# A change to a kernel

A Trainium2 kernel in Tile. Each change is traced through the code before it is run; then its result is given, and at the end why.

## The inputs

From the reference program:

~~~python
D_MODEL = 1024
BATCH = 1
SEQ = 1024
DEPTH = 1
GLA_HEADS = 4
GLA_DK = 128
GLA_DV = 128
GLA_RANK = 16
GLA_TAU = 16.0
GLA_CHUNK = 16
DIL_PATTERNS = ((128, 1), (512, 4), (2048, 16))
DIL_GROUPS = 3
DIL_HEADS = 4
DIL_DH = 128
DIL_BLOCK = 128
N_GROUPS = 4
EXPERTS_PER_GROUP = 8
N_EXPERTS = N_GROUPS * EXPERTS_PER_GROUP
TOP_K = 2
D_EXPERT = 512
MOE_BLOCK = 128
EPS = 1e-6
GLA_QK_W = GLA_HEADS * GLA_DK
GLA_V_W = GLA_HEADS * GLA_DV
DIL_W = DIL_HEADS * DIL_DH
SPLIT_SIZES = (GLA_QK_W, GLA_QK_W, GLA_V_W, GLA_V_W, GLA_RANK) + (DIL_W,) * (3 * DIL_GROUPS)
IN_COLS = sum(SPLIT_SIZES)
SPLIT_POINTS = tuple(int(v) for v in np.cumsum(SPLIT_SIZES)[:-1])
ALIBI_SLOPES = tuple(2.0 ** (-8.0 * (i + 1) / (DIL_GROUPS * DIL_HEADS)) for i in range(DIL_GROUPS * DIL_HEADS))
kernel_name = 'hybrid_gla_dilated_attn_hier_moe'
_drawn_inputs = setup_inputs
def setup_inputs(seed: int = 0) -> dict:
    key = jax.random.key(seed)
    ks = jax.random.split(key, 22)
    def nrm(k, shape, scale):
        return scale * jax.random.normal(k, shape, jnp.float32)
    L = DEPTH
    return {
        'x': nrm(ks[0], (BATCH, SEQ, D_MODEL), 1.0),
        'norm1_g': 1.0 + nrm(ks[1], (L, D_MODEL), 0.02),
        'w_in': nrm(ks[2], (L, D_MODEL, IN_COLS), D_MODEL ** -0.5),
        'w_gla_a2': nrm(ks[3], (L, GLA_RANK, GLA_QK_W), GLA_RANK ** -0.5),
        'b_gla_a': nrm(ks[4], (L, GLA_QK_W), 0.1),
        'gla_out_norm_g': 1.0 + nrm(ks[5], (L, GLA_DV), 0.02),
        'dil_q_norm_g': 1.0 + nrm(ks[6], (L, DIL_GROUPS, DIL_DH), 0.02),
        'dil_k_norm_g': 1.0 + nrm(ks[7], (L, DIL_GROUPS, DIL_DH), 0.02),
        'w_proj_gla': nrm(ks[8], (L, GLA_V_W, D_MODEL), GLA_V_W ** -0.5),
        'w_proj_attn': nrm(ks[9], (L, DIL_W, D_MODEL), DIL_W ** -0.5),
        'w_branch_gate': nrm(ks[10], (L, D_MODEL, 2 * D_MODEL), D_MODEL ** -0.5),
        'b_branch_gate': nrm(ks[11], (L, 2 * D_MODEL), 0.01),
        'w_out': nrm(ks[12], (L, D_MODEL, D_MODEL), D_MODEL ** -0.5),
        'norm2_g': 1.0 + nrm(ks[13], (L, D_MODEL), 0.02),
        'w_router_group': nrm(ks[14], (L, D_MODEL, N_GROUPS), D_MODEL ** -0.5),
        'b_router_group': nrm(ks[15], (L, N_GROUPS), 0.01),
        'w_router_expert': nrm(ks[16], (L, D_MODEL, N_EXPERTS), D_MODEL ** -0.5),
        'b_router_expert': nrm(ks[17], (L, N_EXPERTS), 0.01),
        'w_gate': nrm(ks[18], (L, N_EXPERTS, D_MODEL, D_EXPERT), D_MODEL ** -0.5),
        'w_up': nrm(ks[19], (L, N_EXPERTS, D_MODEL, D_EXPERT), D_MODEL ** -0.5),
        'w_down': nrm(ks[20], (L, N_EXPERTS, D_EXPERT, D_MODEL), D_EXPERT ** -0.5),
    }
def setup_inputs(seed=0):
    import zlib
    import numpy as np
    out = dict(_drawn_inputs(seed))
    spreads = {}
    factors = {'gla_out_norm_g': 3.207,
     'dil_q_norm_g': 5.934,
     'dil_k_norm_g': 8.0,
     'b_branch_gate': 8.0,
     'b_router_group': 63.505,
     'b_router_expert': 4.882,
     'norm2_g': 2.74}
    for name, (base, spread) in spreads.items():
        noise = np.random.default_rng([zlib.crc32(name.encode()), seed]).standard_normal(out[name].shape)
        drawn = base * np.exp(spread * noise) if base else spread * noise
        out[name] = jnp.asarray(drawn.astype(out[name].dtype))
    for name, factor in factors.items():
        out[name] = (out[name] * factor).astype(out[name].dtype)
    return out
~~~

## The kernel

This version passes the check below. Parts that the changes do not touch are left out, as marked.

~~~python
import math
from contextlib import ExitStack
import numpy as np
import concourse.bass as bass
import concourse.tile as tile
from concourse import mybir
F32 = mybir.dt.float32
F32R = mybir.dt.float32r
BF16 = mybir.dt.bfloat16
I32 = mybir.dt.int32
U32 = mybir.dt.uint32
U8 = mybir.dt.uint8
AF = mybir.ActivationFunctionType
OP = mybir.AluOpType
AX = mybir.AxisListType
PSUM = bass.MemoryType.PSUM
S = 1024
D = 1024
KT = 8
H = 4
NT = 8
NE = 32
DE = 512
EPS = 1e-6
SLOPES = [2.0 ** (-8.0 * (i + 1) / 12) for i in range(12)]
DILATION = (1, 4, 16)
NEG = -1.0e30
def _consts():
    r = np.arange(128)
    ident = np.eye(128, dtype=np.float32)
    cum = (r[:, None] <= r[None, :]).astype(np.float32) / 16.0
    mean = np.full((128, 128), 1.0 / 128, np.float32)
    before = (r[:, None] < r[None, :]).astype(np.float32)
    mats = np.concatenate([ident, cum, mean, before, np.ones((128, 128), np.float32)], axis=1)
    bias = np.zeros((3, 128, 4, 256), np.float32)
    for g in range(3):
        if g < 2:
            dist = r[:, None] + 128 - np.arange(256)[None, :]
            ok = (dist >= 0) & (dist <= 128)
        else:
            dist = np.zeros((128, 256), np.int64)
            dist[:, 128:] = (r // 2)[:, None] - (r // 2)[None, :]
            ok = np.zeros((128, 256), bool)
            ok[:, 128:] = ((r % 2)[:, None] == (r % 2)[None, :]) & (dist[:, 128:] >= 0)
        for h in range(4):
            b = -np.float32(SLOPES[4 * g + h]) * (DILATION[g] * dist).astype(np.float32)
            bias[g, :, h, :] = np.where(ok, b, np.float32(NEG))
    slots = np.zeros((NE * S, 2), np.float32)
    slots[:, 0] = S + np.arange(NE * S) % 128
    return {"c_mats": mats, "c_bias": bias, "c_slots": slots}
def _layout(inp):
    a = {k: np.asarray(v)[0] if np.asarray(v).ndim and k != "x" else np.asarray(v) for k, v in inp.items()}
    out = {}
    out["x"] = np.asarray(inp["x"])[0]
    w = a["w_in"].reshape(KT, 128, -1)
    def units(cols, n):
        u = w[:, :, cols].reshape(n, KT // n, 128, -1).transpose(0, 2, 1, 3)
        return u.reshape(n, 128, -1)
# ... lines 59 to 79 left out
    wa = a["w_proj_attn"].reshape(4, 128, 8, 128).transpose(2, 1, 0, 3).reshape(8, 128, 512)
    pair = lambda u, c: np.concatenate([u[c], u[c + 1]], axis=1)
    lst = [pair(wg, c) for c in range(0, 8, 2)]
    for c in range(8):
        lst += [wb[c], wb[8 + c]]
        if c % 2 == 0:
            lst.append(pair(wa, c))
    wo = a["w_out"].reshape(4, 2, 128, 2, 512).transpose(3, 0, 2, 1, 4).reshape(8, 128, 1024)
    out["w_mix"] = np.stack(lst + list(wo))
    out["g1"] = a["norm1_g"][None]
    out["g2"] = a["norm2_g"][None]
# ... lines 91 to 93 left out
    out.update(_consts())
    return {k: np.ascontiguousarray(v) for k, v in out.items()}
class Weights:
    def __init__(self, nc, raw, parts, src):
        self.nc, self.raw, self.parts, self.src = nc, raw, parts, list(src)
        self.ready = []
    def fetch(self, n):
        nc = self.nc
        for _ in range(min(n, len(self.src))):
            src = self.src.pop(0)
            raw = self.raw.tile([128, 1024], F32, name="w_raw")
            nc.sync.dma_start(raw if len(src.shape) == 2 else raw.rearrange("p (k c) -> p k c", k=src.shape[1]), src)
            hi = self.parts.tile([128, 1024], F32R, name="w_hi")
            lo = self.parts.tile([128, 1024], F32R, name="w_lo")
            nc.scalar.copy(hi, raw)
            nc.vector.tensor_tensor(lo, raw, hi[:].bitcast(F32), op=OP.subtract)
            self.ready.append((hi, lo))
    def take(self, n):
        got, self.ready = self.ready[:n], self.ready[n:]
        return got
def kernel_body(tc, out, x, w_in, w_alr, w_a2, gains, b_gate, w_mix, g1, g2, w_r, b_r, w_gate, w_up, w_down,
                c_mats, c_bias, c_slots, dbg=None, upto=9):
    nc = tc.nc
    dbg = dbg or {}
    es = ExitStack()
    consts = es.enter_context(tc.tile_pool(name="consts", bufs=1))
    dram = es.enter_context(tc.tile_pool(name="dram", bufs=1, space=bass.MemoryType.DRAM))
    ps_acc = es.enter_context(tc.tile_pool(name="ps_acc", bufs=3, space=PSUM))
    ps_tp = es.enter_context(tc.tile_pool(name="ps_tp", bufs=2, space=PSUM))
    ps_mm = es.enter_context(tc.tile_pool(name="ps_mm", bufs=3, space=PSUM))
    def acc():
        return ps_acc.tile([128, 512], F32, name="acc")
    def tp():
        return ps_tp.tile([128, 512], F32, name="tp")
    def mm():
        return ps_mm.tile([128, 512], F32, name="mm")
    nc.scalar.preload_act_table_set("natural_log_exp_and_others")
    mats = consts.tile([128, 640], F32, name="mats")
    nc.scalar.dma_start(mats, c_mats)
    ident, cum, mean = mats[:, 0:128], mats[:, 128:256], mats[:, 256:384]
    before, ones = mats[:, 384:512], mats[:, 512:640]
    gcol = consts.tile([128, 7], F32, name="gcol")
    nc.scalar.dma_start(gcol, gains)
    qg = consts.tile([128, 3], F32, name="qg")
    nc.vector.tensor_scalar(qg, gcol[:, 1:4], 128.0 ** -0.5, None, op0=OP.mult)
    eps = consts.tile([128, 1], F32, name="eps")
    nc.vector.memset(eps, EPS)
    bgate = consts.tile([128, 16], F32, name="bgate")
    nc.scalar.dma_start(bgate, b_gate)
    def mm3(ps, a, b, first, last):
        (ah, al), (bh, bl) = a, b
        nc.tensor.matmul(ps, ah, bh, start=first, stop=False)
        nc.tensor.matmul(ps, ah, bl, start=False, stop=False)
        nc.tensor.matmul(ps, al, bh, start=False, stop=last)
    og_dram = dram.tile([128, 4, S], F32, name="og_dram")
    oa_dram = dram.tile([3, 128, NT, 512], F32, name="oa_dram")
    sr_dram = dram.tile([3, 64, 128], F32, name="sr_dram")
    st_dram = dram.tile([3, 8, S], F32, name="st_dram")
    f_dram = dram.tile([3, H, S], F32, name="f_dram")
    yg_dram = dram.tile([KT, 128, S], F32, name="yg_dram")
    h2_dram = dram.tile([S, D], F32, name="h2_dram")
    slots_dram = dram.tile([NE * S, 2], F32, name="slots_dram")
    zt_dram = dram.tile([KT, 128, S], F32, name="zt_dram")
    ph = ExitStack()
    strip = ph.enter_context(tc.tile_pool(name="strip", bufs=2))
    raw = ph.enter_context(tc.tile_pool(name="raw", bufs=3))
    parts = ph.enter_context(tc.tile_pool(name="parts", bufs=5))
    stats = ph.enter_context(tc.tile_pool(name="stats", bufs=1))
    small = ph.enter_context(tc.tile_pool(name="small", bufs=2))
    experts = []
    for e in range(NE):
        for w in (w_gate, w_up):
            v = w[e].rearrange("(p k) c -> p k c", k=KT)
            experts += [v[:, 2 * u:2 * u + 2] for u in range(4)]
        v = w_down[e].rearrange("(p k) c -> p k c", k=4)
        experts += [v[:, k] for k in range(4)]
    W = Weights(nc, raw, parts, [w_in[i] for i in range(52)] + [w_mix[i] for i in range(32)] + experts)
    hT2 = [(strip.tile([128, 4, S], F32R, name="s_hi"), strip.tile([128, 4, S], F32R, name="s_lo")) for _ in range(2)]
    hT = [(hT2[k // 4][0][:, k % 4], hT2[k // 4][1][:, k % 4]) for k in range(KT)]
    a2 = ExitStack()
    kv = a2.enter_context(tc.tile_pool(name="kv", bufs=9))
    work = a2.enter_context(tc.tile_pool(name="work", bufs=2))
    g1b = work.tile([128, D], F32, name="w4k", bufs=5)
    nc.gpsimd.dma_start(g1b, bass.AP(tensor=g1.tensor, offset=g1.offset, ap=[[0, 128], [1, D]]))
    xn = []
    for n in range(NT):
        xt = work.tile([128, D], F32, name="w4k", bufs=5)
        nc.sync.dma_start(xt, x[128 * n:128 * n + 128])
        if n == 1:
            W.fetch(4)
        sq = work.tile([128, D], F32, name="w4k", bufs=5)
        ss = small.tile([128, 1], F32, name="ss")
        nc.scalar.activation(sq, xt, AF.Square, accum_out=ss)
        rs = small.tile([128, 1], F32, name="rs")
# ... lines 188 to 190 left out
        for q in range(2):
            pt = tp()
            for j in range(4):
                k = 4 * q + j
                nc.tensor.transpose(pt[:, 128 * j:128 * j + 128], xt[:, 128 * k:128 * k + 128], ident)
            hi = hT2[q][0][:, :, 128 * n:128 * n + 128]
            pv = pt.rearrange("p (k t) -> p k t", k=4)
            nc.scalar.copy(hi, pv)
            nc.vector.tensor_tensor(hT2[q][1][:, :, 128 * n:128 * n + 128], pv, hi.bitcast(F32), op=OP.subtract)
    def tokens(ap, g, i):
        if g == 0:
            return ap[:, 128 * i:128 * i + 128]
        if g == 1:
            d, b = divmod(i, 2)
            return ap[:, 512 * b + d:512 * b + 512:4]
        return ap[:, i::8]
    def project(g, i, units, act=None):
        act = act or hT
        ps = acc()
        for k in range(KT):
            hi, lo = units[k // 2]
            j = 512 * (k % 2)
            mm3(ps, (tokens(act[k][0], g, i), tokens(act[k][1], g, i)), (hi[:, j:j + 512], lo[:, j:j + 512]), k == 0, k == KT - 1)
        return ps
    def columns(units, hf, act=None):
        act = act or hT
        ps = acc()
        cols = slice(512 * hf, 512 * hf + 512)
        for k, (hi, lo) in enumerate(units):
            mm3(ps, (hi, lo), (act[k][0][:, cols], act[k][1][:, cols]), k == 0, k == len(units) - 1)
        return ps
    def split(hi, lo, src):
        nc.scalar.copy(hi, src)
        nc.vector.tensor_tensor(lo, src, hi.bitcast(F32), op=OP.subtract)
    def cut(unit, j, n):
        return [(unit[0][:, 128 * (j + k):128 * (j + k) + 128], unit[1][:, 128 * (j + k):128 * (j + k) + 128]) for k in range(n)]
    def t2k(shape=(128, 512), dt=F32):
        return work.tile(list(shape), dt, name="t2k", bufs=10)
    def w4k(shape=(128, 1024), dt=F32):
        return work.tile(list(shape), dt, name="w4k", bufs=5)
    def normed(ps, gain, name):
        sq = work.tile([128, 512], F32, name="t2k", bufs=10)
        nc.scalar.activation(sq, ps, AF.Square)
        ss = small.tile([128, 4], F32, name="ss4")
        nc.vector.tensor_reduce(ss, sq.rearrange("p (h e) -> p h e", h=4), axis=AX.X, op=OP.add)
        rs = small.tile([128, 4], F32, name="rs4")
        nc.scalar.activation(rs, ss, AF.Ln, bias=eps, scale=1.0 / 128)
        nc.scalar.activation(rs, rs, AF.Exp, scale=-0.5)
        nn = work.tile([128, 512], F32, name="t2k", bufs=10)
        nc.vector.tensor_tensor(nn.rearrange("p (h e) -> p h e", h=4), ps.rearrange("p (h e) -> p h e", h=4),
                                rs[:, :, None].to_broadcast([128, 4, 128]), op=OP.mult)
        pt = tp()
        for h in range(4):
            nc.tensor.transpose(pt[:, 128 * h:128 * h + 128], nn[:, 128 * h:128 * h + 128], ident)
        res = (kv.tile([128, 512], F32, name=name, bufs=9) if name != "qT" else work.tile([128, 512], F32, name="t2k", bufs=10))
        nc.scalar.activation(res, pt, AF.Copy, scale=gain)
        return res
    def attention(g):
        bias = work.tile([128, 4, 256], F32, name="w4k", bufs=5)
        nc.sync.dma_start(bias, c_bias[g])
        sd = stats.tile([128, NT, 2, 4], F32, name="sd", bufs=2)
        uk = W.take(4)
        W.fetch(4)
        kT = [normed(project(g, i, uk), gcol[:, 4 + g:5 + g], "kT") for i in range(NT)]
        uv = W.take(4)
        W.fetch(4)
        v = []
        for i in range(NT):
            ps = project(g, i, uv)
            vt = kv.tile([128, 512], F32, name="v", bufs=9)
            nc.scalar.copy(vt, ps)
            v.append(vt)
        uq = W.take(4)
        W.fetch(4)
        for i in range(NT):
            qT = normed(project(g, i, uq), qg[:, g:g + 1], "qT")
            first = (g == 0 and i == 0) or (g == 1 and i % 2 == 0) or g == 2
            keys = [i] if first else [i - 1, i]
            n = 128 * len(keys)
            s = work.tile([128, 4, n], F32, name="w4k", bufs=5)
            mx, den = sd[:, i, 0], sd[:, i, 1]
            for hh in range(2):
                ps = mm().rearrange("p (h k) -> p h k", h=2)
                for h2 in range(2):
                    h = 2 * hh + h2
                    for c, j in enumerate(keys):
                        nc.tensor.matmul(ps[:, h2, 128 * c:128 * c + 128], qT[:, 128 * h:128 * h + 128],
                                         kT[j][:, 128 * h:128 * h + 128], start=True, stop=True)
                nc.vector.tensor_tensor(s[:, 2 * hh:2 * hh + 2], ps[:, :, :n], bias[:, 2 * hh:2 * hh + 2, 256 - n:], op=OP.add)
            nc.vector.tensor_reduce(mx, s, axis=AX.X, op=OP.max)
            nm = small.tile([128, 4], F32, name="nm")
# ... lines 282 to 286 left out
            for c, j in enumerate(keys):
# ... lines 288 to 290 left out
                pT = work.tile([128, 512], F32, name="t2k", bufs=10)
# ... lines 292 to 300 left out
            ot = work.tile([128, 512], F32, name="t2k", bufs=10)
            nc.vector.tensor_copy(ot, po)
            nc.sync.dma_start(oa_dram[g, :, i], ot)
        pt = tp()
        nc.tensor.transpose(pt[:64, 0:128], sd.rearrange("p i s h -> p (i s h)"), ident)
        sT = work.tile([64, 128], F32, name="sT", bufs=1)
# ... lines 307 to 310 left out
        else:
            nc.sync.dma_start(sr_dram[g], sT)
            sr = work.tile([8, NT, 128], F32, name="w4k", bufs=5)
            nc.sync.dma_start(sr, sr_dram[g].rearrange("(i c) r -> c i r", i=NT))
            sn = work.tile([8, S], F32, name="w4k", bufs=5)
# ... lines 316 to 318 left out
    wr = raw.tile([128, 1024], F32, name="w_raw")[:, 0:128]
# ... lines 320 to 324 left out
    aT = work.tile([32, S], F32, name="w4k", bufs=5)
    nc.vector.memset(aT, 1.0)
    a2b = work.tile([17, 512], F32, name="t2k", bufs=10)
    nc.sync.dma_start(a2b, w_a2)
    for hf in range(2):
        ps = acc()
        for k in range(KT):
            c = slice(512 * hf, 512 * hf + 512)
            mm3(ps[:16], (wa_h[:, 16 * k:16 * k + 16], wa_l[:, 16 * k:16 * k + 16]), (hT[k][0][:, c], hT[k][1][:, c]),
                k == 0, k == KT - 1)
        nc.vector.tensor_copy(aT[:16, 512 * hf:512 * hf + 512], ps[:16])
    uv = W.take(4)
    W.fetch(4)
    la, v = [], []
    for b in range(NT):
        ps = mm()
        nc.tensor.matmul(ps, tokens(aT[:17], 0, b), a2b, start=True, stop=True)
        t = work.tile([128, 512], F32, name="t2k", bufs=10)
        nc.scalar.activation(t, ps, AF.Abs)
        nc.scalar.activation(t, t, AF.Exp, scale=-1.0)
        nc.scalar.activation(t, t, AF.Ln, bias=1.0)
        lt = kv.tile([128, 512], F32, name="kT", bufs=9)
        nc.vector.scalar_tensor_tensor(lt, ps, 0.0, t, op0=OP.min, op1=OP.subtract)
        la.append(lt)
    for b in range(NT):
        ps = project(0, b, uv)
        vt = kv.tile([128, 512], F32, name="v", bufs=9)
        nc.scalar.copy(vt, ps)
        v.append(vt)
    att = []
    for j in range(3):
        t = consts.tile([128, 128], F32, name=f"att{j}")
        nc.vector.memset(t, 0.0)
        att.append(t)
    for h in range(H):
        uw = W.take(2)
        W.fetch(2 if h < H - 1 else 4)
        qk = []
        for c in range(2):
            t = work.tile([128, S], F32, name="w4k", bufs=5)
            for hf in range(2):
                ps = acc()
                cols = slice(512 * hf, 512 * hf + 512)
                for k in range(KT):
                    j = 256 * (k % 4) + 128 * c
                    hi, lo = uw[k // 4]
                    mm3(ps, (hi[:, j:j + 128], lo[:, j:j + 128]), (hT[k][0][:, cols], hT[k][1][:, cols]), k == 0, k == KT - 1)
                nc.scalar.activation(t[:, cols], ps, AF.Copy, scale=128.0 ** -0.5 if c == 0 else 1.0)
            qk.append(t)
        qT, kT = qk
        og = work.tile([128, S], F32, name="w4k", bufs=5)
        state = None
        for b4 in range(2):
# ... lines 378 to 381 left out
            B = work.tile([128, 512], F32, name="t2k", bufs=10)
            nc.vector.tensor_copy(B, pb)
            qi = work.tile([128, 512], F32, name="t2k", bufs=10)
            nc.scalar.activation(qi, B, AF.Exp)
            dec = small.tile([128, 4], F32, name="dec")
# ... lines 387 to 389 left out
            qt = work.tile([128, 512], F32, name="t2k", bufs=10)
# ... lines 391 to 394 left out
            ke = work.tile([128, 512], F32, name="t2k", bufs=10)
# ... lines 396 to 400 left out
            for j in range(4):
# ... lines 402 to 404 left out
                ek = work.tile([128, 4, 128], F32, name="t2k", bufs=10)
# ... lines 406 to 418 left out
                if b < NT - 1:
                    pk = mm()
                    nc.tensor.transpose(pk[:, 0:128], ke[:, t], ident)
                    kr = work.tile([128, 128], F32, name="kr", bufs=2)
                    nc.scalar.copy(kr, pk[:, 0:128])
                    nc.tensor.matmul(pk[:, 128:256], kr, v[b][:, hd], start=True, stop=True)
                    new = work.tile([128, 128], F32, name="state", bufs=3)
# ... lines 426 to 430 left out
            sq = work.tile([128, 512], F32, name="t2k", bufs=10)
# ... lines 432 to 434 left out
            rs = work.tile([128, 512], F32, name="t2k", bufs=10)
# ... lines 436 to 445 left out
    for h in range(H):
        unit = W.take(1)[0]
        W.fetch(1)
        og = w4k()
        nc.sync.dma_start(og, og_dram[:, h])
        for hf in range(2):
            ps = columns(cut(unit, 0, KT), hf)
            t = t2k()
            nc.scalar.activation(t, ps, AF.Sigmoid)
            nc.vector.tensor_tensor(t, t, ps, op=OP.mult)
            nc.vector.tensor_tensor(t, t, og[:, 512 * hf:512 * hf + 512], op=OP.mult)
            hi = kv.tile([128, 512], F32R, name="kT", bufs=9)
            lo = kv.tile([128, 512], F32R, name="v", bufs=9)
            split(hi[:], lo[:], t)
            ogs.append((hi, lo))
    sd = stats.tile([128, 3, 2, 32], F32, name="sdc")
    for g in range(3):
        for j in range(2):
            nc.sync.dma_start(sd[:, g, j], st_dram[g, 4 * j:4 * j + 4].rearrange("h (c t) -> (h c) t", t=32))
    fac = stats.tile([128, 3, 32], F32, name="fac")
    mx = stats.tile([128, 32], F32, name="mxc")
    tmp = stats.tile([128, 3, 32], F32, name="tmpc")
    nc.vector.tensor_tensor(mx, sd[:, 0, 0], sd[:, 1, 0], op=OP.max)
    nc.vector.tensor_tensor(mx, mx, sd[:, 2, 0], op=OP.max)
    nc.vector.tensor_tensor(fac, sd[:, :, 0], mx[:, None, :].to_broadcast([128, 3, 32]), op=OP.subtract)
    nc.scalar.activation(fac, fac, AF.Exp)
    nc.vector.tensor_tensor(tmp, fac, sd[:, :, 1], op=OP.mult)
# ... lines 473 to 483 left out
        for hf in range(2):
# ... lines 485 to 490 left out
    for h in range(H):
        for hf in range(2):
            o = []
            for g in range(3):
                src = oa_dram[g, :, :, 128 * h:128 * h + 128]
                src = (src[:, 4 * hf:4 * hf + 4], src[:, hf::2], src[:, :, 64 * hf:64 * hf + 64])[g]
                ot, ft = t2k(), t2k()
                nc.sync.dma_start(ot.rearrange("p (i r) -> p i r", i=src.shape[1]), src)
                f = f_dram[g, h:h + 1, 512 * hf:512 * hf + 512]
                nc.sync.dma_start(ft, bass.AP(tensor=f.tensor, offset=f.offset, ap=[[0, 128], [1, 512]]))
                n = (1, 4, 8)[g]
                nc.vector.tensor_tensor(ft.rearrange("p (r i) -> p r i", i=n), ot.rearrange("p (i r) -> p r i", i=n),
                                        ft.rearrange("p (r i) -> p r i", i=n), op=OP.mult)
                o.append(ft)
            nc.vector.tensor_tensor(o[0], o[0], o[1], op=OP.add)
            nc.vector.tensor_tensor(o[0], o[0], o[2], op=OP.add)
            hi = kv.tile([128, 512], F32R, name="kT", bufs=9)
            lo = kv.tile([128, 512], F32R, name="v", bufs=9)
            split(hi[:], lo[:], o[0])
            oas.append((hi, lo))
    for c in range(KT):
        ug, ua = W.take(2)
        W.fetch(2)
        if c % 2 == 0:
            up = W.take(1)[0]
            W.fetch(1)
        yt, zt = w4k(), w4k()
        nc.sync.dma_start(yt, yg_dram[c])
        for hf in range(2):
            cols = slice(512 * hf, 512 * hf + 512)
            sg, sa = t2k(), t2k()
            nc.scalar.activation(sg, columns(cut(ug, 0, KT), hf), AF.Sigmoid, bias=bgate[:, c:c + 1])
            last_sig = nc.scalar.activation(sa, columns(cut(ua, 0, KT), hf), AF.Sigmoid, bias=bgate[:, 8 + c:9 + c])
            ps = acc()
            for h, (hi, lo) in enumerate(cut(up, 4 * (c % 2), H)):
                mm3(ps, (hi, lo), oas[2 * h + hf], h == 0, h == H - 1)
            nc.vector.tensor_tensor(sg, sg, yt[:, cols], op=OP.mult)
            nc.vector.tensor_tensor(sa, sa, ps, op=OP.mult)
            nc.vector.tensor_tensor(zt[:, cols], sg, sa, op=OP.add)
        nc.sync.dma_start(zt_dram[c], zt)
    if "zt" in dbg:
        nc.sync.dma_start(dbg["zt"], zt_dram)
    pre = nc.scalar.preload_act_table_set("natural_log_exp_and_others")
    tc.add_manual_dep(pre.ins, last_sig.ins.name,
                      mybir.DependencyInfo(mybir.DependencyClass.NoSync, mybir.DependencyReason.DATA), reason="table order")
    zT = []
    for q in range(2):
        hi, lo = strip.tile([128, 4, S], F32R, name="s_hi"), strip.tile([128, 4, S], F32R, name="s_lo")
        for j in range(4):
            zr = raw.tile([128, 1024], F32, name="w_raw")
            nc.sync.dma_start(zr, zt_dram[4 * q + j])
            split(hi[:, j], lo[:, j], zr)
            zT.append((hi[:, j], lo[:, j]))
    nc.sync.dma_start(slots_dram, c_slots)
    zero = w4k()
    nc.gpsimd.memset(zero, 0.0)
    nc.gpsimd.dma_start(out[S:S + 128], zero)
    g2b = w4k()
    nc.gpsimd.dma_start(g2b, bass.AP(tensor=g2.tensor, offset=g2.offset, ap=[[0, 128], [1, D]]))
    wr_s = stats.tile([128, KT * 36], F32, name="wr_s")
    nc.gpsimd.dma_start(wr_s, w_r)
    br_s = stats.tile([128, 36], F32, name="br_s")
    nc.gpsimd.dma_start(br_s, bass.AP(tensor=b_r.tensor, offset=b_r.offset, ap=[[0, 128], [1, 36]]))
    i32 = stats.tile([128, NE], F32, name="i32")
    nc.gpsimd.iota(i32, pattern=[[1, NE]], base=0, channel_multiplier=0, allow_small_or_imprecise_dtypes=True)
    tok = stats.tile([128, NT], F32, name="tok")
    nc.gpsimd.iota(tok, pattern=[[128, NT]], base=0, channel_multiplier=1, allow_small_or_imprecise_dtypes=True)
    csum = stats.tile([128, NE], F32, name="csum", bufs=2)
    nc.vector.memset(csum, 0.0)
    x2 = []
    ssq = stats.tile([128, 2, NT], F32, name="ssq")
    def residual(n, hf, units):
        cols = slice(512 * hf, 512 * hf + 512)
        xt = t2k()
        nc.sync.dma_start(xt, x[128 * n:128 * n + 128, cols])
        ps = project(0, n, units, zT)
        t = kv.tile([128, 512], F32, name=("kT", "v")[hf], bufs=9)
        nc.vector.tensor_tensor(t, ps, xt, op=OP.add)
        nc.sync.dma_start(out[128 * n:128 * n + 128, cols], t)
        sq = t2k()
        nc.scalar.activation(sq, t, AF.Square, accum_out=ssq[:, hf, n:n + 1])
        return t
    units = W.take(4)
    W.fetch(4)
    for n in range(NT):
        x2.append(residual(n, 0, units))
    units = W.take(4)
    W.fetch(4)
    scatters = []
    for n in range(NT):
        x2b = residual(n, 1, units)
        rs = small.tile([128, 1], F32, name="rs")
        nc.vector.tensor_tensor(rs, ssq[:, 0, n:n + 1], ssq[:, 1, n:n + 1], op=OP.add)
        nc.scalar.activation(rs, rs, AF.Ln, bias=eps, scale=1.0 / D)
        nc.scalar.activation(rs, rs, AF.Exp, scale=-0.5)
        h2 = w4k()
        for hf, t in enumerate((x2[n], x2b)):
            cols = slice(512 * hf, 512 * hf + 512)
            nc.vector.scalar_tensor_tensor(h2.rearrange("t (k p) -> t p k", k=KT)[:, 64 * hf:64 * hf + 64],
                                           t.rearrange("t (p k) -> t p k", k=KT), rs,
                                           g2b[:, cols].rearrange("t (p k) -> t p k", k=KT), op0=OP.mult, op1=OP.mult)
        nc.sync.dma_start(h2_dram[128 * n:128 * n + 128], h2)
        h2T = w4k()
        for q in range(2):
            pt = tp()
            for j in range(4):
                k = 4 * q + j
                nc.tensor.transpose(pt[:, 128 * j:128 * j + 128], h2[:, 128 * k:128 * k + 128], ident)
            nc.scalar.copy(h2T[:, 512 * q:512 * q + 512], pt)
        pl = mm()
        for k in range(KT):
            nc.tensor.matmul(pl[:, 0:36], h2T[:, 128 * k:128 * k + 128], wr_s[:, 36 * k:36 * k + 36], start=k == 0, stop=k == KT - 1)
        lg = small.tile([128, 40], F32, name="lg")
        nc.vector.memset(lg[:, 4:8], NEG)
        nc.vector.tensor_tensor(lg[:, 0:4], pl[:, 0:4], br_s[:, 0:4], op=OP.add)
        nc.vector.tensor_tensor(lg[:, 8:40], pl[:, 4:36], br_s[:, 4:36], op=OP.add)
        top = small.tile([128, 8], F32, name="top")
        idx = small.tile([128, 8], U32, name="idx")
        nc.vector.max(top, lg[:, 0:8])
        nc.vector.max_index(idx, top, lg[:, 0:8])
        gs = small.tile([128, 1], F32, name="gs")
        nc.vector.tensor_copy(gs, idx[:, 0:1])
        ng = small.tile([128, 1], F32, name="ng")
        nc.vector.tensor_scalar(ng, top[:, 0:1], -1.0, None, op0=OP.mult)
        ge = small.tile([128, 4], F32, name="ge")
        gp = small.tile([128, 1], F32, name="gp")
        nc.scalar.activation(ge, lg[:, 0:4], AF.Exp, bias=ng, accum_out=gp)
        nc.vector.reciprocal(gp, gp)
        pen = small.tile([128, 4], F32, name="pen")
        nc.vector.tensor_scalar(pen, i32[:, 0:4], gs, NEG, op0=OP.not_equal, op1=OP.mult)
        le = small.tile([128, 4, 8], F32, name="le")
        nc.vector.tensor_tensor(le, lg[:, 8:40].rearrange("p (g e) -> p g e", g=4), pen[:, :, None].to_broadcast([128, 4, 8]), op=OP.add)
        lef = le.rearrange("p g e -> p (g e)")
        top2 = small.tile([128, 8], F32, name="top2")
        idx2 = small.tile([128, 8], U32, name="idx2")
        nc.vector.max(top2, lef)
        nc.vector.max_index(idx2, top2, lef)
        ei = small.tile([128, 2], F32, name="ei")
        nc.vector.tensor_copy(ei, idx2[:, 0:2])
        row = small.tile([128, 2, 2], F32, name="row")
        df = small.tile([128, 3], F32, name="df")
# ... lines 632 to 639 left out
        oh = small.tile([128, 2, NE], F32, name="oh")
        for j in range(2):
            nc.vector.tensor_scalar(oh[:, j], i32, ei[:, j:j + 1], None, op0=OP.is_equal)
        cnt = small.tile([128, NE], F32, name="cnt")
        nc.vector.tensor_tensor(cnt, oh[:, 0], oh[:, 1], op=OP.add)
        pr = mm()
# ... lines 646 to 649 left out
        rk = small.tile([128, 2], F32, name="rk")
        nc.vector.tensor_reduce(rk, oh, axis=AX.X, op=OP.add)
        cs = stats.tile([128, NE], F32, name="csum", bufs=2)
        nc.vector.tensor_tensor(cs, csum, cnt, op=OP.add)
        csum = cs
        slot = small.tile([128, 2], I32, name="slot")
        nc.vector.scalar_tensor_tensor(slot, ei, float(S), rk, op0=OP.mult, op1=OP.add)
        for j in range(2):
# ... lines 658 to 661 left out
            scatters.append(i)
    sl = w4k((NE, 128, 2))
    nc.sync.dma_start(sl, slots_dram.rearrange("(e s) c -> e s c", e=NE)[:, 0:128])
    pt = tp()
    nc.tensor.transpose(pt[:, 0:NE], sl[:, :, 0], ident[:NE, :NE])
    nc.tensor.transpose(pt[:, NE:2 * NE], sl[:, :, 1], ident[:NE, :NE])
    sidx = stats.tile([128, NE], I32, name="sidx")
    gidx = stats.tile([128, NE], I32, name="gidx")
    wts = stats.tile([128, NE], F32, name="wts")
    nc.vector.tensor_copy(sidx, pt[:, 0:NE])
    nc.vector.tensor_scalar(gidx, pt[:, 0:NE], float(S - 1), None, op0=OP.min)
    nc.vector.tensor_copy(wts, pt[:, NE:2 * NE])
    if "x2" in dbg:
        nc.sync.dma_start(dbg["h2"], h2_dram)
        nc.sync.dma_start(dbg["slots"], slots_dram)
        nc.sync.dma_start(dbg["sidx"], sidx)
        nc.sync.dma_start(dbg["wts"], wts)
    def gather(gi):
        xg = w4k()
        nc.gpsimd.indirect_dma_start(out=xg[:], out_offset=None, in_=h2_dram[:, :], in_offset=bass.IndirectOffsetOnAxis(ap=gi, axis=0),
                                     bounds_check=S - 1, oob_is_err=True)
        return xg
    def expert(gi, si, wt, more):
        xg = gather(gi)
        xh, xl = w4k(dt=F32R), w4k(dt=F32R)
        for q in range(2):
            pt = tp()
            for j in range(4):
                k = 4 * q + j
                nc.tensor.transpose(pt[:, 128 * j:128 * j + 128], xg[:, 128 * k:128 * k + 128], ident)
            split(xh[:, 512 * q:512 * q + 512], xl[:, 512 * q:512 * q + 512], pt)
        xT = [(xh[:, 128 * k:128 * k + 128], xl[:, 128 * k:128 * k + 128]) for k in range(KT)]
        a = t2k()
        pg = project(0, 0, more(), xT)
        nc.scalar.activation(a, pg, AF.Silu)
        pu = project(0, 0, more(), xT)
        ap = t2k()
        nc.vector.tensor_tensor(ap.rearrange("t (k p) -> t p k", k=4), a.rearrange("t (p k) -> t p k", k=4),
                                pu.rearrange("t (p k) -> t p k", k=4), op=OP.mult)
        pt = tp()
        for k in range(4):
            nc.tensor.transpose(pt[:, 128 * k:128 * k + 128], ap[:, 128 * k:128 * k + 128], ident)
        ah, al = t2k(dt=F32R), t2k(dt=F32R)
        split(ah[:], al[:], pt)
        units = more()
        y = w4k()
        for hf in range(2):
            ps = acc()
            for k in range(4):
                c = slice(128 * k, 128 * k + 128)
                mm3(ps, (ah[:, c], al[:, c]), (units[k][0][:, 512 * hf:512 * hf + 512], units[k][1][:, 512 * hf:512 * hf + 512]),
                    k == 0, k == 3)
            nc.scalar.activation(y[:, 512 * hf:512 * hf + 512], ps, AF.Copy, scale=wt)
        nc.gpsimd.indirect_dma_start(out=out[:, :], out_offset=bass.IndirectOffsetOnAxis(ap=si, axis=0), in_=y[:], in_offset=None,
                                     bounds_check=S + 127, oob_is_err=True, compute_op=OP.add)
    def more():
        got = W.take(4)
        W.fetch(4)
        return got
    for e in range(NE):
        expert(gidx[:, e:e + 1], sidx[:, e:e + 1], wts[:, e:e + 1], more)
    pc = mm()
    nc.tensor.matmul(pc[:, 0:NE], ones, csum, start=True, stop=True)
    ex = small.tile([128, NE], F32, name="ex")
# ... lines 726 to 729 left out
    for st in (1, 2, 4, 8, 16):
        nx = small.tile([128, NE], F32, name="cum_e")
# ... lines 732 to 734 left out
    past = small.tile([128, NE], F32, name="past")
    nc.vector.tensor_scalar(past, cum_e, tok[:, 0:1], None, op0=OP.is_le)
    eb = small.tile([128, 3], F32, name="eb")
# ... lines 738 to 741 left out
    pt = tp()
    for j in range(2):
        nc.tensor.transpose(pt[:1, 128 * j:128 * j + 128], eb[:, j:j + 1], ident)
    lst = stats.tile([1, 33], I32, name="lst")
# ... lines 746 to 748 left out
    with tc.For_i(0, todo, 1) as i:
# ... lines 750 to 752 left out
        sb = small.tile([128, 2], F32, name="sb")
        nc.sync.dma_start(sb, slots_dram[bass.ds(e * S + b * 128 + 128, 128)])
        si = small.tile([128, 1], I32, name="si")
        gi = small.tile([128, 1], I32, name="gi")
        nc.vector.tensor_copy(si, sb[:, 0:1])
        nc.vector.tensor_scalar(gi, sb[:, 0:1], float(S - 1), None, op0=OP.min)
        vs = [w[bass.ds(e, 1)].rearrange("o (p k) c -> p (o k) c", k=KT) for w in (w_gate, w_up)]
        srcs = [v[:, 2 * u:2 * u + 2] for v in vs for u in range(4)]
        v = w_down[bass.ds(e, 1)].rearrange("o (p k) c -> p (o k) c", k=4)
        srcs += [v[:, k] for k in range(4)]
        Wb = Weights(nc, raw, parts, srcs)
        def more_b():
            Wb.fetch(4)
            return Wb.take(4)
        expert(gi[:], si[:], sb[:, 1:2], more_b)
    a2.close()
    ph.close()
    es.close()
OUT = (S + 128, D)
_OUTS = [(OUT, "float32")]
def kernel(**inputs):
# ... lines 774 to 777 left out
    for name, a in _layout(inputs).items():
        arrays[f"in_{name}_dram"] = a
        args[name] = nc.dram_tensor(f"in_{name}_dram", a.shape, mybir.dt.from_np(a.dtype), kind="ExternalInput").ap()
    out = nc.dram_tensor("out_0_dram", OUT, F32, kind="ExternalOutput").ap()
# ... lines 782 to 786 left out
~~~

## The check

Each version is built for the chip and then run in the instruction-level simulator with its race detector on. The run must end, and the outputs must be finite and agree with the reference within bounds. A version can fail by a data race, a semaphore race, a deadlock, NaN or inf, wrong values, a read of memory that it has not written, or a refusal by the build. The simulator fills memory that was never written with NaN and refuses most reads of bytes that still belong to an earlier tile. Tile gives a tile its slot at its first write; tiles of one tag take their slots in the order in which the code first writes them, while other ready work may be reordered; a deadlock over slots is found when the kernel is built.

## Change 1, to the kernel above

~~~diff
--- before.py
+++ after.py
@@ -94,19 +94,19 @@
     out.update(_consts())
     return {k: np.ascontiguousarray(v) for k, v in out.items()}
 class Weights:
-    def __init__(self, nc, raw, parts, src):
-        self.nc, self.raw, self.parts, self.src = nc, raw, parts, list(src)
-        self.ready = []
+    def __init__(self, nc, src, room):
+        self.nc, self.src, self.room = nc, list(src), room
+        self.ready, self.i = [], 0
     def fetch(self, n):
         nc = self.nc
         for _ in range(min(n, len(self.src))):
             src = self.src.pop(0)
-            raw = self.raw.tile([128, 1024], F32, name="w_raw")
+            raw, part = self.room(self.i)
+            self.i += 1
             nc.sync.dma_start(raw if len(src.shape) == 2 else raw.rearrange("p (k c) -> p k c", k=src.shape[1]), src)
-            hi = self.parts.tile([128, 1024], F32R, name="w_hi")
-            lo = self.parts.tile([128, 1024], F32R, name="w_lo")
+            hi, lo = part[:, 0], part[:, 1]
             nc.scalar.copy(hi, raw)
-            nc.vector.tensor_tensor(lo, raw, hi[:].bitcast(F32), op=OP.subtract)
+            nc.vector.tensor_tensor(lo, raw, hi.bitcast(F32), op=OP.subtract)
             self.ready.append((hi, lo))
     def take(self, n):
         got, self.ready = self.ready[:n], self.ready[n:]
@@ -155,11 +155,29 @@
     slots_dram = dram.tile([NE * S, 2], F32, name="slots_dram")
     zt_dram = dram.tile([KT, 128, S], F32, name="zt_dram")
     ph = ExitStack()
-    strip = ph.enter_context(tc.tile_pool(name="strip", bufs=2))
     raw = ph.enter_context(tc.tile_pool(name="raw", bufs=3))
     parts = ph.enter_context(tc.tile_pool(name="parts", bufs=5))
     stats = ph.enter_context(tc.tile_pool(name="stats", bufs=1))
     small = ph.enter_context(tc.tile_pool(name="small", bufs=2))
+    work = ph.enter_context(tc.tile_pool(name="work", bufs=2))
+    a2 = ExitStack()
+    strip = a2.enter_context(tc.tile_pool(name="strip", bufs=8))
+    kv = a2.enter_context(tc.tile_pool(name="kv", bufs=9))
+    def strips():
+        two = [(strip.tile([128, 2, S], F32R, name="strip"), strip.tile([128, 2, S], F32R, name="strip")) for _ in range(4)]
+        return two, [(two[k // 2][0][:, k % 2], two[k // 2][1][:, k % 2]) for k in range(KT)]
+    hT2, hT = strips()
+    def ka4(shape=(128, 1024), dt=F32):
+        return kv.tile(list(shape), dt, name="ka", bufs=5)
+    def kb4(shape=(128, 1024), dt=F32):
+        return kv.tile(list(shape), dt, name="kb", bufs=4)
+    def room(i):
+        return raw.tile([128, 1024], F32, name="w_raw"), parts.tile([128, 2, 1024], F32R, name="part")
+    def room2(i):
+        r = raw.tile([128, 1024], F32, name="w_raw") if i % 8 in (0, 3, 6) else mraw.tile([128, 1024], F32, name="m_raw")
+        p = parts.tile([128, 2, 1024], F32R, name="part") if i % 13 in (0, 3, 6, 8, 11) else \
+            mparts.tile([128, 2, 1024], F32R, name="m_part")
+        return r, p
     experts = []
     for e in range(NE):
         for w in (w_gate, w_up):
@@ -167,12 +185,7 @@
             experts += [v[:, 2 * u:2 * u + 2] for u in range(4)]
         v = w_down[e].rearrange("(p k) c -> p k c", k=4)
         experts += [v[:, k] for k in range(4)]
-    W = Weights(nc, raw, parts, [w_in[i] for i in range(52)] + [w_mix[i] for i in range(32)] + experts)
-    hT2 = [(strip.tile([128, 4, S], F32R, name="s_hi"), strip.tile([128, 4, S], F32R, name="s_lo")) for _ in range(2)]
-    hT = [(hT2[k // 4][0][:, k % 4], hT2[k // 4][1][:, k % 4]) for k in range(KT)]
-    a2 = ExitStack()
-    kv = a2.enter_context(tc.tile_pool(name="kv", bufs=9))
-    work = a2.enter_context(tc.tile_pool(name="work", bufs=2))
+    W = Weights(nc, [w_in[i] for i in range(52)] + [w_mix[i] for i in range(32)], room)
     g1b = work.tile([128, D], F32, name="w4k", bufs=5)
     nc.gpsimd.dma_start(g1b, bass.AP(tensor=g1.tensor, offset=g1.offset, ap=[[0, 128], [1, D]]))
     xn = []
@@ -193,10 +206,11 @@
             for j in range(4):
                 k = 4 * q + j
                 nc.tensor.transpose(pt[:, 128 * j:128 * j + 128], xt[:, 128 * k:128 * k + 128], ident)
-            hi = hT2[q][0][:, :, 128 * n:128 * n + 128]
-            pv = pt.rearrange("p (k t) -> p k t", k=4)
-            nc.scalar.copy(hi, pv)
-            nc.vector.tensor_tensor(hT2[q][1][:, :, 128 * n:128 * n + 128], pv, hi.bitcast(F32), op=OP.subtract)
+            for j in range(2):
+                hi, lo = (t[:, :, 128 * n:128 * n + 128] for t in hT2[2 * q + j])
+                pv = pt[:, 256 * j:256 * j + 256].rearrange("p (k t) -> p k t", k=2)
+                nc.scalar.copy(hi, pv)
+                nc.vector.tensor_tensor(lo, pv, hi.bitcast(F32), op=OP.subtract)
     def tokens(ap, g, i):
         if g == 0:
             return ap[:, 128 * i:128 * i + 128]
@@ -228,7 +242,7 @@
         return work.tile(list(shape), dt, name="t2k", bufs=10)
     def w4k(shape=(128, 1024), dt=F32):
         return work.tile(list(shape), dt, name="w4k", bufs=5)
-    def normed(ps, gain, name):
+    def normed(ps, gain, res):
         sq = work.tile([128, 512], F32, name="t2k", bufs=10)
         nc.scalar.activation(sq, ps, AF.Square)
         ss = small.tile([128, 4], F32, name="ss4")
@@ -242,7 +256,6 @@
         pt = tp()
         for h in range(4):
             nc.tensor.transpose(pt[:, 128 * h:128 * h + 128], nn[:, 128 * h:128 * h + 128], ident)
-        res = (kv.tile([128, 512], F32, name=name, bufs=9) if name != "qT" else work.tile([128, 512], F32, name="t2k", bufs=10))
         nc.scalar.activation(res, pt, AF.Copy, scale=gain)
         return res
     def attention(g):
@@ -251,19 +264,24 @@
         sd = stats.tile([128, NT, 2, 4], F32, name="sd", bufs=2)
         uk = W.take(4)
         W.fetch(4)
-        kT = [normed(project(g, i, uk), gcol[:, 4 + g:5 + g], "kT") for i in range(NT)]
+        kT = []
+        for i in range(NT):
+            if i % 2 == 0:
+                t = ka4()
+            kT.append(normed(project(g, i, uk), gcol[:, 4 + g:5 + g], t[:, 512 * (i % 2):512 * (i % 2) + 512]))
         uv = W.take(4)
         W.fetch(4)
         v = []
         for i in range(NT):
             ps = project(g, i, uv)
-            vt = kv.tile([128, 512], F32, name="v", bufs=9)
-            nc.scalar.copy(vt, ps)
-            v.append(vt)
+            if i % 2 == 0:
+                t = kb4()
+            v.append(t[:, 512 * (i % 2):512 * (i % 2) + 512])
+            nc.scalar.copy(v[i], ps)
         uq = W.take(4)
         W.fetch(4)
         for i in range(NT):
-            qT = normed(project(g, i, uq), qg[:, g:g + 1], "qT")
+            qT = normed(project(g, i, uq), qg[:, g:g + 1], t2k())
             first = (g == 0 and i == 0) or (g == 1 and i % 2 == 0) or g == 2
             keys = [i] if first else [i - 1, i]
             n = 128 * len(keys)
@@ -343,14 +361,17 @@
         nc.scalar.activation(t, ps, AF.Abs)
         nc.scalar.activation(t, t, AF.Exp, scale=-1.0)
         nc.scalar.activation(t, t, AF.Ln, bias=1.0)
-        lt = kv.tile([128, 512], F32, name="kT", bufs=9)
+        if b % 2 == 0:
+            l2 = ka4()
+        lt = l2[:, 512 * (b % 2):512 * (b % 2) + 512]
         nc.vector.scalar_tensor_tensor(lt, ps, 0.0, t, op0=OP.min, op1=OP.subtract)
         la.append(lt)
     for b in range(NT):
         ps = project(0, b, uv)
-        vt = kv.tile([128, 512], F32, name="v", bufs=9)
-        nc.scalar.copy(vt, ps)
-        v.append(vt)
+        if b % 2 == 0:
+            v2 = kb4()
+        v.append(v2[:, 512 * (b % 2):512 * (b % 2) + 512])
+        nc.scalar.copy(v[b], ps)
     att = []
     for j in range(3):
         t = consts.tile([128, 128], F32, name=f"att{j}")
@@ -454,9 +475,9 @@
             nc.scalar.activation(t, ps, AF.Sigmoid)
             nc.vector.tensor_tensor(t, t, ps, op=OP.mult)
             nc.vector.tensor_tensor(t, t, og[:, 512 * hf:512 * hf + 512], op=OP.mult)
-            hi = kv.tile([128, 512], F32R, name="kT", bufs=9)
-            lo = kv.tile([128, 512], F32R, name="v", bufs=9)
-            split(hi[:], lo[:], t)
+            pr = (ka4 if hf == 0 else kb4)((128, 2, 512), F32R)
+            hi, lo = pr[:, 0], pr[:, 1]
+            split(hi, lo, t)
             ogs.append((hi, lo))
     sd = stats.tile([128, 3, 2, 32], F32, name="sdc")
     for g in range(3):
@@ -504,9 +525,9 @@
                 o.append(ft)
             nc.vector.tensor_tensor(o[0], o[0], o[1], op=OP.add)
             nc.vector.tensor_tensor(o[0], o[0], o[2], op=OP.add)
-            hi = kv.tile([128, 512], F32R, name="kT", bufs=9)
-            lo = kv.tile([128, 512], F32R, name="v", bufs=9)
-            split(hi[:], lo[:], o[0])
+            pr = (ka4 if hf == 0 else kb4)((128, 2, 512), F32R)
+            hi, lo = pr[:, 0], pr[:, 1]
+            split(hi, lo, o[0])
             oas.append((hi, lo))
     for c in range(KT):
         ug, ua = W.take(2)
@@ -533,14 +554,11 @@
     pre = nc.scalar.preload_act_table_set("natural_log_exp_and_others")
     tc.add_manual_dep(pre.ins, last_sig.ins.name,
                       mybir.DependencyInfo(mybir.DependencyClass.NoSync, mybir.DependencyReason.DATA), reason="table order")
-    zT = []
-    for q in range(2):
-        hi, lo = strip.tile([128, 4, S], F32R, name="s_hi"), strip.tile([128, 4, S], F32R, name="s_lo")
-        for j in range(4):
-            zr = raw.tile([128, 1024], F32, name="w_raw")
-            nc.sync.dma_start(zr, zt_dram[4 * q + j])
-            split(hi[:, j], lo[:, j], zr)
-            zT.append((hi[:, j], lo[:, j]))
+    _, zT = strips()
+    for k in range(KT):
+        zr = raw.tile([128, 1024], F32, name="w_raw")
+        nc.sync.dma_start(zr, zt_dram[k])
+        split(zT[k][0], zT[k][1], zr)
     nc.sync.dma_start(slots_dram, c_slots)
     zero = w4k()
     nc.gpsimd.memset(zero, 0.0)
@@ -564,7 +582,9 @@
         xt = t2k()
         nc.sync.dma_start(xt, x[128 * n:128 * n + 128, cols])
         ps = project(0, n, units, zT)
-        t = kv.tile([128, 512], F32, name=("kT", "v")[hf], bufs=9)
+        if hf == 0:
+            x2.append((ka4 if n < 5 else kb4)())
+        t = x2[n][:, cols]
         nc.vector.tensor_tensor(t, ps, xt, op=OP.add)
         nc.sync.dma_start(out[128 * n:128 * n + 128, cols], t)
         sq = t2k()
@@ -573,19 +593,20 @@
     units = W.take(4)
     W.fetch(4)
     for n in range(NT):
-        x2.append(residual(n, 0, units))
+        residual(n, 0, units)
     units = W.take(4)
     W.fetch(4)
     scatters = []
     for n in range(NT):
-        x2b = residual(n, 1, units)
+        residual(n, 1, units)
         rs = small.tile([128, 1], F32, name="rs")
         nc.vector.tensor_tensor(rs, ssq[:, 0, n:n + 1], ssq[:, 1, n:n + 1], op=OP.add)
         nc.scalar.activation(rs, rs, AF.Ln, bias=eps, scale=1.0 / D)
         nc.scalar.activation(rs, rs, AF.Exp, scale=-0.5)
         h2 = w4k()
-        for hf, t in enumerate((x2[n], x2b)):
+        for hf in range(2):
             cols = slice(512 * hf, 512 * hf + 512)
+            t = x2[n][:, cols]
             nc.vector.scalar_tensor_tensor(h2.rearrange("t (k p) -> t p k", k=KT)[:, 64 * hf:64 * hf + 64],
                                            t.rearrange("t (p k) -> t p k", k=KT), rs,
                                            g2b[:, cols].rearrange("t (p k) -> t p k", k=KT), op0=OP.mult, op1=OP.mult)
@@ -676,21 +697,29 @@
         nc.sync.dma_start(dbg["slots"], slots_dram)
         nc.sync.dma_start(dbg["sidx"], sidx)
         nc.sync.dma_start(dbg["wts"], wts)
+    a2.close()
+    a2 = ExitStack()
+    mparts = a2.enter_context(tc.tile_pool(name="mparts", bufs=8))
+    mraw = a2.enter_context(tc.tile_pool(name="mraw", bufs=5))
+    mx4 = a2.enter_context(tc.tile_pool(name="mx4", bufs=4))
+    W = Weights(nc, experts, room2)
+    W.fetch(8)
     def gather(gi):
         xg = w4k()
         nc.gpsimd.indirect_dma_start(out=xg[:], out_offset=None, in_=h2_dram[:, :], in_offset=bass.IndirectOffsetOnAxis(ap=gi, axis=0),
                                      bounds_check=S - 1, oob_is_err=True)
         return xg
-    def expert(gi, si, wt, more):
+    def rows(gi):
         xg = gather(gi)
-        xh, xl = w4k(dt=F32R), w4k(dt=F32R)
+        xh, xl = mx4.tile([128, D], F32R, name="xT"), mx4.tile([128, D], F32R, name="xT")
         for q in range(2):
             pt = tp()
             for j in range(4):
                 k = 4 * q + j
                 nc.tensor.transpose(pt[:, 128 * j:128 * j + 128], xg[:, 128 * k:128 * k + 128], ident)
             split(xh[:, 512 * q:512 * q + 512], xl[:, 512 * q:512 * q + 512], pt)
-        xT = [(xh[:, 128 * k:128 * k + 128], xl[:, 128 * k:128 * k + 128]) for k in range(KT)]
+        return [(xh[:, 128 * k:128 * k + 128], xl[:, 128 * k:128 * k + 128]) for k in range(KT)]
+    def expert(xT, si, wt, more):
         a = t2k()
         pg = project(0, 0, more(), xT)
         nc.scalar.activation(a, pg, AF.Silu)
@@ -718,8 +747,12 @@
         got = W.take(4)
         W.fetch(4)
         return got
+    nxt = rows(gidx[:, 0:1])
     for e in range(NE):
-        expert(gidx[:, e:e + 1], sidx[:, e:e + 1], wts[:, e:e + 1], more)
+        xT = nxt
+        if e < NE - 1:
+            nxt = rows(gidx[:, e + 1:e + 2])
+        expert(xT, sidx[:, e:e + 1], wts[:, e:e + 1], more)
     pc = mm()
     nc.tensor.matmul(pc[:, 0:NE], ones, csum, start=True, stop=True)
     ex = small.tile([128, NE], F32, name="ex")
@@ -760,11 +793,11 @@
         srcs = [v[:, 2 * u:2 * u + 2] for v in vs for u in range(4)]
         v = w_down[bass.ds(e, 1)].rearrange("o (p k) c -> p (o k) c", k=4)
         srcs += [v[:, k] for k in range(4)]
-        Wb = Weights(nc, raw, parts, srcs)
+        Wb = Weights(nc, srcs, room2)
         def more_b():
             Wb.fetch(4)
             return Wb.take(4)
-        expert(gi[:], si[:], sb[:, 1:2], more_b)
+        expert(rows(gi[:]), si[:], sb[:, 1:2], more_b)
     a2.close()
     ph.close()
     es.close()
~~~

### Trace

1. The hunks, in order.
- `Weights`: tiles come from `room(i)`; `hi`, `lo` are halves of one [128,2,1024] `part`.
- Pools: `work` moves into `ph`; `a2` holds `strip` (8 slots of [128,2,1024]) and `kv` (`ka` 5, `kb` 4 slots of 4 KiB). `room2` is added.
- `W` lists only the 52+32 non-expert units.
- First transposes: `pt` is evacuated in two 256-column halves into `hT2[2*q+j]`.
- `normed` receives `res`.
- `attention`: `kT`, `v` paired into `ka`, `kb` tiles.
- GLA `la`, `v`: the same pairing.
- `ogs`, `oas`: [128,2,512] tiles, `ka` for hf 0, `kb` for hf 1.
- `zT` comes from `strips()`.
- `residual`: `x2[n]` is one [128,1024] tile.
- `a2` closes and reopens with `mparts` (8), `mraw` (5), `mx4` (4); new `W`, `W.fetch(8)`; `rows` is split from `expert`.
- Expert loop: `rows(e+1)` precedes `expert(e)`; the `For_i` body uses `room2` and `rows`.

2. Space per partition. Does SBUF grow? `strip` was 2 tags × 2 × 16 = 64 KiB and is 8 × 8 = 64. `kv` was 18 × 2 = 36 and is (5+4) × 4 = 36. `parts` was 10 × 4 and is 5 × 8 = 40. After `a2.close()`: 64 + 20 + 16 = 100 KiB, equal to the 64 + 36 freed. Printed growth is zero. The allocation of `wa_h`, `wa_l` (lines 320 to 324) is left out, so the full total cannot be formed.

3. `hT` indices. For q=1, j=1: `pv = pt[:, 256:512]` holds k = 6, 7 and goes to `hT2[3][0][:, :, 128n:128n+128]`. `hT[6]` is `two[3][.][:, 0]` and `hT[7]` is `two[3][.][:, 1]`. For q=0, j=0, k = 0, 1 land in `two[0]`. With n = 0..7 all 1024 columns of all eight tiles are written.

4. PSUM bank of `pt`. The j=1 `nc.scalar.copy(hi, pv)` reads columns 256..511, and the j=0 `tensor_tensor(lo, pv, ...)` reads columns 0..255 of the same bank. No data flows between them. Can they overlap? The Trainium skill, "PSUM — Partial Sum Buffer", states that a ScalarE read and a VectorE read on one bank and quadrant collide even at disjoint columns. Both are slices of the single tile `pt = tp()`, and Tile serializes accesses by two engines to one bank within a tensor. The subtract has one PSUM input, and both outputs are in SBUF. The pair is ordered.

5. `strip` slots. `hT` fills all 8. `zT` needs 8 more, first written by `split(zT[k][0], zT[k][1], zr)`. The last printed readers of `hT` are the `columns(...)` calls of the merge loop, written earlier and needing nothing from `zT`. `zr` at k reads `zt_dram[k]`, stored at trip c=k. No cycle forms.

6. `ka`/`kb` occupancy.
- `attention`: i = 0, 2, 4, 6 open four `ka` and four `kb` tiles; odd i writes columns 512..1023 of the previous tile. `t` is rebound between the loops, and `kT` keeps its own slices.
- GLA: four `ka` (`l2`) and four `kb` (`v2`), live through the head loop.
- `ogs`, then `oas`: four of each.
- `x2`: n = 0..4 take all five `ka`, n = 5..7 take three `kb`. The `oas` tiles they displace are last read in the merge loop, on which `project(0, n, units, zT)` already depends.

`kb` has no spare slot, so each phase's first `kb` write waits for a release by the phase before. Can that wait block its own releaser? The waiting `nc.scalar.copy(v[i], ps)` holds an `acc` bank, but the earlier phase's `acc` tiles are first written before it in tag order. The calls of `attention` and the readers of `ogs` are left out. No printed phase exceeds 5 and 4.

7. `x2` reads. The hf=0 loop writes `x2[n][:, 0:512]`. `residual(n, 1, units)` writes 512..1023 before the `scalar_tensor_tensor` of trip n reads both halves. `x2.append` runs only at hf 0, so the index is n. Every byte read has a writer.

8. `normed(..., t2k())`. The tile is created before `sq` and `nn` but gets its slot at `activation(res, pt, ...)`, the place where `res` was written before. The order of first writes in `t2k` is unchanged.

9. First `W`. It has 84 units. Printed takes: 12 per `attention`, 4 + 8 + 4 in GLA, 16 + 4 in the merge, 8 for `w_out`. With three attentions and the four `wg` pairs of `w_mix` that gives 36 + 16 + 4 + 20 + 8 = 84. The final fetch finds `src` empty and `min(n, len(self.src))` is 0. The expert fetches that drop out here held only `w_raw` and part slots; no data wait leaves with them.

10. Pool switch. Is a `strip` or `kv` tile read after `a2.close()`? `sidx`, `gidx`, `wts`, `csum`, `tok` are in `stats`; `w4k` and `t2k` are in `work`, now under `ph`. `room2` names `mraw` and `mparts`, bound before its first call, and `more` reads the rebound `W` when called. New tiles in the freed bytes are written before they are read: the DMA fills `m_raw`, copy and subtract fill both halves of `m_part`, and `split` at q = 0, 1 fills `xh` and `xl`.

11. `room2` rings. Any 8 consecutive i use 3 `w_raw` and 5 `m_raw`; any 13 use 5 `part` and 8 `m_part`. After `W.fetch(8)`, the first `more()` takes 0..3 and fetches 8..11: 12 live. Of 0..11, units 0, 3, 6, 8, 11 go to `part` (5) and seven to `m_part`. The second `more()` fetches 12..15: unit 12 takes the eighth `m_part`, and 13 needs the slot of unit 0, whose matmuls are already written. In general unit i waits at most for i−13. There are 384 units and 96 takes of 4; the last takes 380..383, so none is left holding a slot at the `For_i`. Inside it `Wb.i` restarts at 0 and repeats the split of 0..11, which fits.

12. `mx4` and `w4k`. `rows(0)` and `rows(1)` fill four slots. `rows(2)` waits for the gate and up matmuls of expert 0, written earlier. At e=31 no `rows` is called and `xT` is `rows(31)`. `w4k` now carries only `xg` and `y`, at most three wanted at once of five. `tp` order is rows(e+1) twice, then expert e, each bank released by its own `split`.

13. Moved gather. It reads `h2_dram` and `gidx`, both complete before the loop, and never `out`. Consecutive accumulating scatters need a completion wait, by the Trainium skill, "DMA: Bandwidth & Descriptors". Did the order rest on the gather between them? The queue does not order their writes. Each scatter names `out=out[:, :]`, the whole tensor, from which Tile's write-after-write tracking draws the wait. Expert e still pairs `gidx[:, e]` with `sidx[:, e]` and `wts[:, e]`.

14. Weighing. Space is level, all slot rings close, and indices agree. The riskiest new access is the split evacuation of one `pt` bank by two engines, closed by both halves being slices of `pt = tp()`. Residual risk lies in unprinted tags of `parts` or `kv` and in the reuse of the freed pool bytes. The version is expected to pass.

Verdict before the run: it passes the check (chance of passing: 80 in 100).

### Result

The version passed the check.

## Why change 1 passed

A near version deadlocked:

~~~text
DeadlockException: Deadlock detected!
Tile lg_8369 (needed by I-8370, InstMemset from kernel.py::624) is waiting for a slot of tag 'lg' (without tag= or offset=, a tile's tag is its name) of pool 'small' (bufs=2); all of that tag's slots are held by lg_8134, lg_8251.
Tile ka_5990 (needed by I-5991, InstTensorCopy from kernel.py::236) is waiting for a slot of tag 'ka' (without tag= or offset=, a tile's tag is its name) of pool 'kv' (bufs=5); all of that tag's slots are held by ka_5777, ka_5809, ka_5848, ka_5919, ka_5951.
[cut]
~~~

From that version to this one (the hunks that bear on the fault; 6 others are left out):

~~~diff
--- before.py
+++ after.py
@@ -475,5 +476,5 @@
             nc.vector.tensor_tensor(t, t, ps, op=OP.mult)
             nc.vector.tensor_tensor(t, t, og[:, 512 * hf:512 * hf + 512], op=OP.mult)
-            pr = (ka4 if hf + h % 2 < 2 else kb4)((128, 2, 512), F32R)
+            pr = (ka4 if hf == 0 else kb4)((128, 2, 512), F32R)
             hi, lo = pr[:, 0], pr[:, 1]
             split(hi, lo, t)
@@ -525,5 +526,5 @@
             nc.vector.tensor_tensor(o[0], o[0], o[1], op=OP.add)
             nc.vector.tensor_tensor(o[0], o[0], o[2], op=OP.add)
-            pr = (ka4 if hf + h % 2 < 2 else kb4)((128, 2, 512), F32R)
+            pr = (ka4 if hf == 0 else kb4)((128, 2, 512), F32R)
             hi, lo = pr[:, 0], pr[:, 1]
             split(hi, lo, o[0])
~~~

The rule comes from the code and the message: tiles of one tag that are needed together must fit its slots, five for `ka` (`bufs=5`) and four for `kb`.

The tight place is the eight `(hi, lo)` pairs. The merge loop reads `oas[2 * h + hf]` for every `h` and `hf` on each of its eight trips, so no pair is released early. `pr = (ka4 if hf == 0 else kb4)(...)` puts four on each tag.

The near version chose `ka4 if hf + h % 2 < 2`. That sends (h, hf) = (0,0), (0,1), (1,0), (2,0), (2,1), (3,0) to `ka` and two pairs to `kb`: six tiles for five slots. The message shows `ka_5990` waiting behind five holders. The id gaps 32, 39, 71, 32, 39 fit that order, with 71 = 32 + 39 spanning the `kb` pair (1,1).

The message does not name the loop. It is likely `ogs`, which comes first and has extra work (`W.fetch(1)`, the `og` load) between heads; its readers are left out. The `oas` line has the same excess on printed code; no run that mends only one line is shown. The `lg` wait is likely downstream. The kernel before the change gave `kT` and `v` nine slots each for eight tiles. The deadlock was found while building, so no program reached a chip.

The trace in hindsight. Step 6 decided it: four `ka` and four `kb` tiles for `ogs` and for `oas`, five and three for `x2`. Step 14 named the `pt` bank as riskiest, while the near version broke on this count.

Steps 2, 6 and 9 rested on left-out lines: the allocation of `wa_h` and `wa_l`, the readers of `ogs`, the calls of `attention` and the four `wg` takes. Steps 4, 10 and 13 rested on Tile's ordering. The result settles the space, the slot rings and the reuse of the freed pool bytes for the build and the simulator; the chip was not run.

To carry over. When a change packs tiles into shared tags and picks the tag by an expression of the loop indices, enumerate the expression for every trip. Compare the tiles that a later loop needs together with each tag's `bufs`.
